# A change to a kernel

A Trainium2 kernel in Tile for eight cores. Each change is traced through the code before it is run; then its result is given, and at the end why.

## The inputs

From the reference program:

~~~python
D_MODEL = 2048
BATCH = 1
SEQ = 256
DEPTH = 1
CHUNK = 64
MEM_LEN = 256
Q_BLOCK = 128
TOKEN_BLOCK = 128
EPS = 1e-6
ROPE_THETA = 10000.0
A_WIDTH = D_MODEL // 2
A_HEADS = 8
A_HEAD_DIM = A_WIDTH // A_HEADS
IDX_HEADS = 16
IDX_DIM = 64
TOP_K_MAX = 256
POOL_WIDTH = D_MODEL // 4
POOL_WINDOWS = (2, 4, 8, 16)
POOL_GROUP = POOL_WIDTH // 4
M_WIDTH = D_MODEL // 4
M_HEADS = 4
M_HEAD_DIM = M_WIDTH // M_HEADS
IN_SPLITS = (A_WIDTH, A_WIDTH, A_WIDTH, IDX_HEADS * IDX_DIM, IDX_DIM, IDX_HEADS, POOL_WIDTH, M_WIDTH)
IN_WIDTH = 3 * A_WIDTH + IDX_HEADS * IDX_DIM + IDX_DIM + IDX_HEADS + POOL_WIDTH + M_WIDTH
MIX_WIDTH = A_WIDTH + POOL_WIDTH + M_WIDTH
PEER_HEADS = 8
N_KEYS = 128
N_EXPERTS = N_KEYS * N_KEYS
PEER_TOPK = 16
PEER_KEY_DIM = 256
kernel_name = 'hybrid_dsa_pool_mem_peer_block'
_drawn_inputs = setup_float32
def setup_float32(seed: int = 0) -> dict:
    key = jax.random.key(0)
    ks = jax.random.split(key, 20)
    f32 = jnp.float32
    def nrm(k, shape, scale):
        return jax.random.normal(k, shape, f32) * scale
    def gain(k, shape):
        return 1.0 + 0.02 * jax.random.normal(k, shape, f32)
    L = DEPTH
    return {
        'x': jax.random.normal(ks[0], (BATCH, SEQ, D_MODEL), f32),
        'mem': jax.random.normal(ks[1], (BATCH, MEM_LEN, D_MODEL), f32),
        'attn_norm_gain': gain(ks[2], (L, D_MODEL)),
        'w_in': nrm(ks[3], (L, D_MODEL, IN_WIDTH), D_MODEL ** -0.5),
        'q_norm_gain': gain(ks[4], (L, A_HEAD_DIM)),
        'k_norm_gain': gain(ks[5], (L, A_HEAD_DIM)),
        'pool_w': nrm(ks[6], (L, len(POOL_WINDOWS), POOL_GROUP, POOL_GROUP), POOL_GROUP ** -0.5),
        'pool_scale': gain(ks[7], (L, POOL_WIDTH)),
        'mem_norm_gain': gain(ks[8], (L, D_MODEL)),
        'w_mem_kv': nrm(ks[9], (L, D_MODEL, 2 * M_WIDTH), D_MODEL ** -0.5),
        'mq_norm_gain': gain(ks[10], (L, M_HEAD_DIM)),
        'mk_norm_gain': gain(ks[11], (L, M_HEAD_DIM)),
        'w_out': nrm(ks[12], (L, MIX_WIDTH, D_MODEL), MIX_WIDTH ** -0.5),
        'ffn_norm_gain': gain(ks[13], (L, D_MODEL)),
        'peer_w_q': nrm(ks[14], (L, D_MODEL, PEER_HEADS * PEER_KEY_DIM), D_MODEL ** -0.5),
        'peer_sub_keys_1': nrm(ks[15], (L, N_KEYS, PEER_KEY_DIM // 2), (PEER_KEY_DIM // 2) ** -0.5),
        'peer_sub_keys_2': nrm(ks[16], (L, N_KEYS, PEER_KEY_DIM // 2), (PEER_KEY_DIM // 2) ** -0.5),
        'peer_u': nrm(ks[17], (L, N_EXPERTS, D_MODEL), D_MODEL ** -0.5),
        'peer_v': nrm(ks[18], (L, N_EXPERTS, D_MODEL), 0.5),
    }
def setup_float32(seed=0):
    import zlib
    import numpy as np
    out = dict(_drawn_inputs(seed))
    spreads = {}
    factors = {'q_norm_gain': 14.053,
     'k_norm_gain': 11.666,
     'mem_norm_gain': 6.411,
     'mq_norm_gain': 6.713,
     'mk_norm_gain': 7.367,
     'pool_scale': 8.0,
     'ffn_norm_gain': 5.012}
    for name, (base, spread) in spreads.items():
        noise = np.random.default_rng([zlib.crc32(name.encode()), seed]).standard_normal(out[name].shape)
        drawn = base * np.exp(spread * noise) if base else spread * noise
        out[name] = jnp.asarray(drawn.astype(out[name].dtype))
    for name, factor in factors.items():
        out[name] = (out[name] * factor).astype(out[name].dtype)
    return out
def setup_inputs():
    return {k: jnp.asarray(v).astype(jnp.bfloat16) for k, v in setup_float32(0).items()}
~~~

## The kernel

This version passes the check below.

~~~python
import numpy as np
import concourse.bass as bass
from concourse import mybir
from concourse.alu_op_type import AluOpType as A
BF = mybir.dt.bfloat16
F16 = mybir.dt.float16
F32 = mybir.dt.float32
U32 = mybir.dt.uint32
AF = mybir.ActivationFunctionType
X = mybir.AxisListType.X
GROUPS = [list(range(8))]
C8 = ("core_a", "core_b", "hbm")
C4 = ("core_a", "core_b")
NEG = -1.0e30
EPS = 1e-6
def input_shard_spec():
    return {
        "w_out": (None, None, C8),
        "w_mem_kv": (None, None, C8),
        "peer_w_q": (None, None, C8),
        "peer_u": (None, C8, None),
        "peer_v": (None, C8, None),
        "ffn_norm_gain": (None, C8),
        "pool_w": (None, C4, None, None),
        "pool_scale": (None, C4),
    }
def _tables():
    pos = np.arange(256, dtype=np.float32)
    def cs(half):
        inv = (np.float32(10000.0) ** (-np.arange(half, dtype=np.float32) / np.float32(half))).astype(np.float32)
        ang = (pos[:, None] * inv[None, :]).astype(np.float32)
        c, s = np.cos(ang), np.sin(ang)
        return np.concatenate([c, c], 1), np.concatenate([-s, s], 1)
    c1, s1 = cs(64)
    c2, s2 = cs(32)
    def tok(t):
        return np.ascontiguousarray(t.reshape(2, 128, -1).transpose(1, 0, 2)).astype(np.float32)
    rope_i = tok(np.concatenate([c2, s2], 1))
    rope_q = tok(np.concatenate([c1, s1], 1))
    band = np.zeros((4, 256, 256), np.float32)
    for g, w in enumerate((2, 4, 8, 16)):
        for t2 in range(256):
            lo = max(t2 + 1 - w, 0)
            band[g, lo:t2 + 1, t2] = 1.0 / (t2 + 1 - lo)
            band[g, t2, t2] -= 1.0
    chunk = np.arange(256) // 64
    causal = np.where(chunk[None, :] <= chunk[:, None], 0.0, NEG).astype(np.float32)
    cm = np.zeros((8, 32, 256), np.float32)
    for c in range(8):
        for tt in range(2):
            cm[c, tt * 16:(tt + 1) * 16] = causal[tt * 128 + c * 16: tt * 128 + (c + 1) * 16]
    ib = np.zeros((8, 128, 24), np.float32)
    ib[:, :, 0:16] = np.arange(16)
    for c in range(8):
        ib[c, :, 16] = 16 * c
        ib[c, :, 17] = c % 2
        ib[c, :, 18] = 1 - c % 2
        ib[c, :, 19] = 1 if c < 4 else 0
        ib[c, :, 20] = 0 if c < 4 else 1
    sel = np.zeros((128, 2, 32), np.float32)
    for p in range(128):
        for j in range(2):
            sel[p, j, j * 16 + p % 16] = 1
    return rope_i, rope_q, band.astype(np.float16), cm, ib, sel
def kernel(tc, ins, outs):
    nc = tc.nc
    out = outs[0]
    ri_np, rq_np, band_np, cm_np, ib_np, sel_np = _tables()
    ri_d = nc.inline_tensor(ri_np, name="ri_tab")
    rq_d = nc.inline_tensor(rq_np, name="rq_tab")
    band_d = nc.inline_tensor(band_np, name="band_tab")
    cm_d = nc.inline_tensor(cm_np, name="cm_tab")
    ib_d = nc.inline_tensor(ib_np, name="ib_tab")
    sel_d = nc.inline_tensor(sel_np, name="sel_tab")
    pid = nc.sync.partition_id()
    pair = pid // 2
    pid_v = nc.vector.partition_id()
    pid_s = nc.scalar.partition_id()
    V, S, P, T = nc.vector, nc.scalar, nc.gpsimd, nc.tensor
    dma = nc.sync.dma_start
    def after(i, j):
        tc.add_manual_dep(i.ins, j.ins.name, mybir.DependencyInfo(mybir.DependencyClass.Sync, mybir.DependencyReason.DATA), reason="pace the DMA queue")
    x = ins["x"][0]
    mem = ins["mem"][0]
    w_in = ins["w_in"][0].rearrange("(k p) c -> p k c", p=128)
    w_mem = ins["w_mem_kv"][0].rearrange("(p k) c -> p k c", p=128)
    w_out = ins["w_out"][0].rearrange("(k p) c -> p k c", p=128)
    w_q = ins["peer_w_q"][0].rearrange("(R m j t) c -> m R j (t c)", R=8, m=8, j=16)
    pu_ = ins["peer_u"][0].rearrange("(a p) d -> p a d", p=128)
    pq_ = ins["peer_u"][0].rearrange("(a b i) (q d) -> a q i b d", b=4, i=32, q=4)
    pv_ = ins["peer_v"][0].rearrange("(a p) d -> p a d", p=128)
    S.preload_act_table_set("natural_log_exp_and_others")
    keep = tc.alloc_tile_pool(name="keep", bufs=1)
    k = keep
    idf = k.tile([128, 128], F32, name="idf")
    P.memset(idf[:], 1.0)
    P.affine_select(out=idf[:], in_=idf[:], pattern=[[-1, 128]], compare_op=A.is_equal, fill=0.0, base=0, channel_multiplier=1)
    idb = k.tile([128, 128], BF, name="idb")
    V.tensor_copy(idb[:], idf[:])
    idh = k.tile([128, 128], F16, name="idh")
    V.tensor_copy(idh[:], idf[:])
    epst = k.tile([128, 1], F32, name="epst")
    V.memset(epst[:], EPS)
    ones = k.tile([128, 1], BF, name="ones")
    V.memset(ones[:], 1.0)
    onesb = k.tile([8, 128], BF, name="onesb")
    V.memset(onesb[:], 1.0)
    onesf = k.tile([128, 128], F32, name="onesf")
    V.memset(onesf[:], 1.0)
    UT = k.tile([128, 16, 2048], BF, name="UT")
    kT = k.tile([128, 2, 128], F32, name="kT")
    x2T = k.tile([128, 2, 256], F32, name="x2T")
    rstd_t = k.tile([128, 2], F32, name="rstd_t")
    fl = k.tile([128, 24], F32, name="fl")
    rbc = k.tile([128, 256], BF, name="rbc")
    gx = k.tile([128, 3, 256], BF, name="gx")
    hn = k.tile([128, 16, 256], BF, name="hn")
    ps = tc.alloc_tile_pool(name="ps", bufs=1, space=bass.MemoryType.PSUM)
    def pA(shape, dt=F32, name="pA"):
        return ps.tile(shape, dt, name=name, tag="A", bufs=4)
    PE, ACT, DVE, POOL = mybir.EngineType.PE, mybir.EngineType.Activation, mybir.EngineType.DVE, mybir.EngineType.Pool
    def pR(shape, dt=F32):
        return ps.tile(shape, dt, name="pR", tag="R", bufs=4)
    e = tc.alloc_tile_pool(name="early", bufs=1)
    def et(shape, dt, name, tag=None, bufs=1):
        return e.tile(shape, dt, name=name, tag=tag or name, bufs=bufs)
    class Exchange:
        def __init__(self, bufs, sems, stream=None):
            self.ctx = tc.collective(replica_groups=GROUPS, shared_outs=bufs, sems=sems, stream=stream)
            self.cc = self.ctx.__enter__()
            self.sems = list(self.cc.sems)
        def send(self, parts, **kw):
            sem = self.sems.pop(0)
            inc = 0
            for dst, src, rp, ra in parts:
                inc += self.cc.remote_dma_broadcast_einops(dst, src, remote_sem=sem, **({"repeat": rp} if rp else {"rearrange": ra}), **kw)
            self.cc.wait_inc(sem, inc, acquire=[p[0] for p in parts])
            if self.ctx:
                self.ctx.__exit__(None, None, None)
                self.ctx = None
        def gather(self, dst, src, pattern, **kw):
            self.send([(dst, src, pattern, None)], **kw)
    rc = et([128, 2, 256], F32, "rc")
    mask = et([128, 2, 256], BF, "mask")
    wz = et([128, 256], BF, "wz")
    V.memset(wz[:], 0.0)
    grow = et([32, 128], BF, "grow")
    V.memset(grow[:], 0.0)
    dma(out=grow[0:16, :], in_=ins["attn_norm_gain"][0].rearrange("(k p) -> k p", p=128))
    pdma = nc.gpsimd.dma_start
    xt = et([128, 2, 2048], BF, "xt", "s")
    wA = et([128, 16, 208], BF, "wA", "wA")
    def load_wA(q4):
        dma(out=wA[:, 4 * q4:4 * q4 + 4, 0:128], in_=w_in[:, 4 * q4:4 * q4 + 4, bass.ds(pid * 128 + 3072, 128)])
        dma(out=wA[:, 4 * q4:4 * q4 + 4, 128:208], in_=w_in[:, 4 * q4:4 * q4 + 4, 4096:4176])
    for q4 in range(4):
        if q4 == 2:
            load_wA(0)
        dma(out=xt[:, :, q4 * 512:q4 * 512 + 512], in_=x.rearrange("(j p) d -> p j d", p=128)[:, :, q4 * 512:q4 * 512 + 512])
    for q4 in range(1, 4):
        load_wA(q4)
    rope_i = et([128, 2, 128], F32, "rope_i")
    dma(out=rope_i[:], in_=ri_d[:, :, :])
    mt = [et([128, 2048], BF, f"m{j}", f"m{j}") for j in range(2)]
    for j in range(2):
        dma(out=mt[j][:], in_=mem[j * 128:(j + 1) * 128, :])
    wM = et([128, 16, 128], BF, "wM")
    dma(out=wM[:], in_=w_mem)
    wk_ = et([128, 16, 128], BF, "wk_", "wk_")
    dma(out=wk_[:], in_=w_in[:, :, bass.ds(pid * 128 + 1024, 128)])
    sel = et([128, 2, 32], F32, "sel")
    pdma(out=sel[:], in_=sel_d[:, :, :])
    dma(out=fl[:], in_=ib_d[bass.ds(pid, 1), :, :].rearrange("o p f -> (o p) f"))
    gmb = et([128, 16], BF, "gmb")
    pdma(out=gmb[:], in_=ins["mem_norm_gain"][0].rearrange("(p k) -> p k", k=16))
    cm = et([32, 256], F32, "cm")
    dma(out=cm[:], in_=cm_d[bass.ds(pid, 1), :, :].rearrange("o p f -> (o p) f"))
    grow2 = et([32, 128], BF, "grow2")
    V.memset(grow2[:], 0.0)
    gf = et([128, 2], BF, "gf")
    pdma(out=gf[:], in_=ins["ffn_norm_gain"][0].rearrange("(p t) -> p t", t=2))
    pdma(out=grow2[2:3, :], in_=ins["pool_scale"][:, :])
    pdma(out=grow2[3:4, :], in_=ins["mq_norm_gain"][:, :])
    pdma(out=grow2[4:5, :], in_=ins["mk_norm_gain"][:, :])
    rope = et([128, 2, 256], F32, "rope")
    dma(out=rope[:], in_=rq_d[:, :, :])
    gb = et([128, 2, 128], BF, "gb")
    for i, nme in enumerate(("q_norm_gain", "k_norm_gain")):
        dma(out=gb[:, i, :], in_=ins[nme][:, :].to_broadcast([128, 128]))
    band = et([128, 2, 256], F16, "band")
    dma(out=band[:], in_=band_d[bass.ds(pair, 1), :, :].rearrange("o (k p) f -> p (o k) f", p=128))
    pw = et([128, 128], BF, "pw")
    dma(out=pw[:], in_=ins["pool_w"][0, 0])
    wD = et([128, 16, 128], BF, "wD")
    ex1 = Exchange([rc[:], mask[:]], 3)
    order_ = tc.manual_schedule(engines={PE, ACT, DVE, POOL})
    order_.__enter__()
    def copy_scaled(dst, src, scale):
        S.activation(dst, src, AF.Copy, scale=scale)
    def fill(n):
        w = pR([128, 256])
        for _ in range(n):
            T.matmul(w[:], wz[:, 0:128], wz[:], start=True, stop=True)
    fill(14)
    gT = et([128, 32], F32, "gT")
    gtp = pR([128, 32], BF)
    T.transpose(gtp[:], grow[:, :], idb[0:32, 0:32])
    V.tensor_copy(gT[:, 0:16], gtp[:, 0:16])
    ss4 = et([128, 2, 2], F32, "ss4")
    junk = et([128, 2, 1024], BF, "junk", "xf")
    def sq_x(j, hf):
        S.activation(junk[:, hf, :], xt[:, j, hf * 1024:hf * 1024 + 1024], AF.Square, accum_out=ss4[:, j, hf:hf + 1])
    xp = et([128, 16, 256], BF, "xp", "xhi")
    whi, wlo = (UT[:, 2 * i:2 * i + 2, :].rearrange("p a b -> p (a b)")[:, 0:3328].rearrange("p (k c) -> p k c", k=16) for i in range(2))
    wfull = UT[:, 4:8, :].rearrange("p a b -> p (a b)").bitcast(F32)[:, 0:3328].rearrange("p (k c) -> p k c", k=16)
    tps = [pA([128, 4, 256], BF) for _ in range(4)]
    def tp_x(q4):
        for kk in range(4):
            c = q4 * 4 + kk
            for j in range(2):
                T.transpose(tps[q4][:, kk, j * 128:(j + 1) * 128], xt[:, j, c * 128:(c + 1) * 128], idb[:])
    zA = [pR([128, 208]) for _ in range(2)]
    def zmm(w, q4, first=False, last=False):
        for kk in range(4):
            c = q4 * 4 + kk
            for j in range(2):
                T.matmul(zA[j][:], xp[:, c, j * 128:(j + 1) * 128], w[:, c, :], start=(first and kk == 0), stop=(last and kk == 3))
    def copy_x(q4, eng):
        eng(xp[:, 4 * q4:4 * q4 + 4, :], tps[q4][:])
    def split_w(q4, n):
        for c in range(4 * q4, 4 * q4 + 4):
            V.tensor_scalar(out=whi[:, c, :], in0=wA[:, c, :], scalar1=gT[:, c:c + 1], scalar2=None, op0=A.mult)
        for c in range(4 * q4, 4 * q4 + 4):
            if c < 4 * q4 + n:
                V.scalar_tensor_tensor(out=wlo[:, c, :], in0=wA[:, c, :], scalar=gT[:, c:c + 1], in1=whi[:, c, :], op0=A.mult, op1=A.subtract)
            else:
                P.tensor_tensor(out=wfull[:, c, :], in0=wA[:, c, :], in1=gT[:, c:c + 1].to_broadcast([128, 208]), op=A.mult)
                P.tensor_tensor(out=wlo[:, c, :], in0=wfull[:, c, :], in1=whi[:, c, :], op=A.subtract)
    for q4 in range(4):
        tp_x(q4)
        fill(3)
    copy_x(0, S.copy)
    copy_x(1, S.copy)
    split_w(0, 2)
    copy_x(2, V.tensor_copy)
    copy_x(3, V.tensor_copy)
    split_w(1, 3)
    split_w(2, 3)
    split_w(3, 3)
    for j, hf in ((0, 0), (1, 0), (0, 1), (1, 1)):
        sq_x(j, hf)
    zmm(whi, 0, True)
    zmm(wlo, 0)
    for q4 in (1, 2):
        zmm(whi, q4)
        zmm(wlo, q4)
    zmm(whi, 3)
    zmm(wlo, 3, last=True)
    fill(9)
    qkT = et([64, 3, 256], F32, "qkT")
    rts = []
    for j in range(2):
        z3 = zA[j][:, 0:192].rearrange("p (h d) -> p h d", h=3)
        c2, sa, sb_ = (rope_i[:, j, a:b].unsqueeze(1).to_broadcast([128, 3, b - a]) for a, b in ((0, 64), (64, 96), (96, 128)))
        r = et([128, 3, 64], F32, "ri", "rq", 2)
        t2 = et([128, 3, 64], F32, "ti", "tq2", 2)
        rts.append(r)
        V.tensor_tensor(out=r[:], in0=z3, in1=c2, op=A.mult)
        V.tensor_tensor(out=t2[:, :, 0:32], in0=z3[:, :, 32:64], in1=sa, op=A.mult)
        V.tensor_tensor(out=t2[:, :, 32:64], in0=z3[:, :, 0:32], in1=sb_, op=A.mult)
        V.tensor_tensor(out=r[:], in0=r[:], in1=t2[:], op=A.add)
    def inverse(ss, nm):
        lnm = et([128, 2], F32, nm + "ln")
        r = et([128, 2], F32, nm + "r")
        S.activation(lnm[:], ss, AF.Ln, scale=1.0 / 2048, bias=epst[:])
        S.activation(r[:], lnm[:], AF.Exp, scale=-0.5)
        return lnm, r
    def block_scale(ss, nm):
        tot = pR([128, 2])
        T.matmul(tot[:], onesf[:], ss, start=True, stop=True)
        sums = et([128, 3], F32, nm + "sum")
        lns = et([128, 1], F32, nm + "lns")
        s = et([128, 1], F32, nm + "s")
        S.activation(sums[:, 0:2], tot[:], AF.Copy, accum_out=sums[:, 2:3])
        S.activation(lns[:], sums[:, 2:3], AF.Ln, scale=1.0 / (256 * 2048), bias=epst[:])
        S.activation(s[:], lns[:], AF.Exp, scale=-0.5)
        return lns, s
    ssx = et([128, 2], F32, "ssx")
    P.tensor_tensor(out=ssx[:], in0=ss4[:, :, 0], in1=ss4[:, :, 1], op=A.add)
    wMg = et([128, 16, 128], F16, "wMg")
    for q4 in range(4):
        sl = slice(4 * q4, 4 * q4 + 4)
        P.tensor_tensor(out=wMg[:, sl, :], in0=wM[:, sl, :], in1=gmb[:, sl].unsqueeze(2).to_broadcast([128, 4, 128]), op=A.mult)
    lnx, rx = inverse(ssx[:], "sx")
    dg = et([128, 2, 128], F32, "dg", "wk")
    for j in range(2):
        copy_scaled(dg[:, j, :], idf[:], rx[:, j:j + 1])
    wi = et([128, 2, 2], F32, "wi")
    for j in range(2):
        S.copy(wi[:, j, :], zA[j][:, bass.ds(pid_s * 2 + 192, 2)])
    for j in range(2):
        tq = pR([64, 3, 128])
        for h in range(2):
            T.transpose(tq[:, h, :], rts[j][:, h, :], idf[:])
        T.matmul(tq[:, 2, :], rts[j][:, 2, :], dg[:, j, :], start=True, stop=True)
        V.tensor_copy(qkT[:, :, j * 128:(j + 1) * 128], tq[:])
        fill(1)
    ssm = et([128, 2], F32, "ssm")
    def sq_mem(j):
        S.activation(UT[:, 14 + j, :], mt[j][:], AF.Square, accum_out=ssm[:, j:j + 1])
    sq_mem(0)
    lnsx, sx = block_scale(ssx[:], "sx")
    fill(6)
    gs = et([128, 16], F32, "gs")
    copy_scaled(gs[:], gT[:, 0:16], sx[:])
    xf = et([128, 16, 256], F16, "xf", "xf")
    def xf_act(c):
        copy_scaled(xf[:, c, :], tps[c // 4][:, c % 4, :], gs[:, c:c + 1])
    def xf_dve(c):
        return V.tensor_scalar(out=xf[:, c, :], in0=tps[c // 4][:, c % 4, :], scalar1=gs[:, c:c + 1], scalar2=None, op0=A.mult)
    def scaled_eps(lnm, lns, nm):
        d = et([128, 2], F32, nm + "d")
        P.tensor_tensor(out=d[:], in0=lnm[:], in1=lns[:].to_broadcast([128, 2]), op=A.subtract)
        rv = et([128, 2], F32, nm + "v")
        S.activation(rv[:], d[:], AF.Exp, scale=-0.5)
        em = et([128, 2], F32, nm + "e")
        S.activation(em[:], d[:], AF.Exp)
        P.tensor_scalar(out=em[:], in0=em[:], scalar1=EPS, scalar2=None, op0=A.mult)
        return em, rv
    spart = et([128, 2, 256], F32, "spart")
    for j in range(2):
        raw = [pR([128, 256]) for _ in range(2)]
        for h in (1, 0):
            T.matmul(raw[h][:], qkT[:, h, j * 128:(j + 1) * 128], qkT[:, 2, :], start=True, stop=True)
        r1 = et([128, 256], F32, "r1", "zs", 2)
        S.activation(r1[:], raw[1][:], AF.Relu)
        V.tensor_scalar(out=spart[:, j, :], in0=raw[0][:], scalar1=0.0, scalar2=wi[:, j, 0:1], op0=A.max, op1=A.mult)
        V.scalar_tensor_tensor(out=spart[:, j, :], in0=r1[:], scalar=wi[:, j, 1:2], in1=spart[:, j, :], op0=A.mult, op1=A.add)
        ex1.send([(rc[:, j, :], spart[:, j, :], None, "R (S p) f -> S (R p) f")])
        for c in (2 * j, 2 * j + 1):
            xf_act(c)
    for c in range(4, 12):
        d = xf_dve(c)
        if c == 8:
            gate = d
    for c in range(12, 16):
        xf_act(c)
    epsx, rvx = scaled_eps(lnx, lnsx, "ex")
    tpm = []
    def tp_m(q4):
        tp = pA([128, 4, 256], BF)
        tpm.append(tp)
        for kk in range(4):
            c = q4 * 4 + kk
            for j in range(2):
                T.transpose(tp[:, kk, j * 128:(j + 1) * 128], mt[j][:].rearrange("t (p k) -> t k p", k=16)[:, c, :], idb[:])
    mf = [et([128, 8, 256], BF, f"mf{i}", t) for i, t in enumerate(("wA", "mf1"))]
    def proj(act, w, between=None, bank=pR):
        z = bank([128, 2, 128])
        for j in range(2):
            if j and between:
                between()
            for c in range(16):
                T.matmul(z[:, j, :], act(c)[:, j * 128:(j + 1) * 128], w[:, c, :], start=(c == 0), stop=(c == 15))
        return z
    def xfc(c):
        return xf[:, c, :]
    def inv_rms(z, em, nm):
        ss = et([128, 2], F32, nm + "ss")
        rs = et([128, 2], F32, nm + "rs")
        for j in range(2):
            jk = et([128, 128], F32, "jk", "jk", 1)
            S.activation(jk[:], z[:, j, :], AF.Square, accum_out=ss[:, j:j + 1])
        for j in range(2):
            S.activation(rs[:, j:j + 1], ss[:, j:j + 1], AF.Ln, scale=1.0 / 128, bias=em[:, j:j + 1])
        S.activation(rs[:], rs[:], AF.Exp, scale=-0.5)
        return rs
    def to_T(src, dst, scale=None, dve=False):
        tq = pR([128, 256], F16)
        for j in range(2):
            T.transpose(tq[:, j * 128:(j + 1) * 128], src[:, j, :], idh[:])
        if dve and scale is None:
            V.tensor_copy(dst, tq[:])
        elif dve:
            V.tensor_scalar(out=dst, in0=tq[:], scalar1=scale, scalar2=None, op0=A.mult)
        elif scale is None:
            S.copy(dst, tq[:])
        else:
            copy_scaled(dst, tq[:], scale)
    SC = 128.0 ** -0.5
    def mf_act(q4):
        S.copy(mf[q4 // 2][:, 4 * (q4 % 2):4 * (q4 % 2) + 4, :], tpm[q4][:])
    def mf_dve(q4):
        V.tensor_copy(mf[q4 // 2][:, 4 * (q4 % 2):4 * (q4 % 2) + 4, :], tpm[q4][:])
    tp_m(0)
    mf_act(0)
    sq_mem(1)
    zk_ = pR([128, 2, 128])
    def k_proj(j, cs):
        for c in cs:
            T.matmul(zk_[:, j, :], xf[:, c, j * 128:(j + 1) * 128], wk_[:, c, :], start=(c == 0), stop=(c == 11))
    seen = [0, 1, 2, 3, 4, 5, 12, 13, 6, 7, 14, 15, 8, 9, 10, 11]
    k_proj(0, seen[:10])
    gtp = pR([128, 32], BF)
    T.transpose(gtp[:], grow2[:, :], idb[0:32, 0:32])
    V.tensor_copy(gT[:, 16:32], gtp[:, 0:16])
    V.tensor_copy(gT[:, 16:18], gf[:])
    tp_m(1)
    mf_dve(1)
    k_proj(0, seen[10:])
    scp = pR([32, 256])
    for j in range(2):
        T.matmul(scp[:], sel[:, j, :], rc[:, j, :], start=(j == 0), stop=(j == 1))
    sc = et([32, 256], F32, "sc")
    arrived = V.tensor_tensor(out=sc[:], in0=scp[:], in1=cm[:], op=A.add)
    for q4 in (2, 3):
        tp_m(q4)
        mf_act(q4)
    k_proj(1, seen)
    wqv = et([128, 2, 16, 128], BF, "wqv", "s")
    wqkv = {"q": wqv[:, 0], "k": wk_[:], "v": wqv[:, 1]}
    dma(out=wqkv["q"], in_=w_in[:, :, bass.ds(pid * 128, 128)])
    chain = []
    chain.append(dma(out=wD[:], in_=w_in[:, :, bass.ds(pair * 128 + 4176 + (pid % 2) * 512, 128)]))
    for hf in range(2):
        chain.append(dma(out=wqkv["v"][:, hf * 8:hf * 8 + 8, :], in_=w_in[:, hf * 8:hf * 8 + 8, bass.ds(pid * 128 + 2048, 128)]))
    wo = et([128, 16, 256], BF, "wo", "xhi")
    for hf in range(2):
        chain.append(dma(out=wo[:, hf * 8:hf * 8 + 8, :], in_=w_out[:, hf * 8:hf * 8 + 8, :]))
    wq = et([128, 8, 512], BF, "wq", "xlo")
    wq_first = [dma(out=wq[:, m, :], in_=w_q[m]) for m in range(2)]
    xc = et([128, 2, 256], BF, "xc")
    chain.append(dma(out=xc[:], in_=x.rearrange("(j p) d -> p j d", p=128)[:, :, bass.ds(pid * 256, 256)]))
    keyn = et([128, 2, 128], BF, "keyn")
    chain.append(dma(out=keyn[:, 0, :], in_=ins["peer_sub_keys_1"][0]))
    chain.append(dma(out=keyn[:, 1, :], in_=ins["peer_sub_keys_2"][0]))
    un = []
    def load_uq(a):
        t = keep.tile([128, 2048], BF, name="un", tag="un", bufs=4)
        un.append(t)
        return [dma(out=t[32 * q:32 * q + 32, :].rearrange("p (b d) -> p b d", b=4), in_=pq_[a, q]) for q in range(4)]
    ropeA = et([128, 2, 2, 128], F32, "ropeA")
    ropeB = et([128, 2, 2, 128], F32, "ropeB")
    def rope_tables(i):
        P.tensor_tensor(out=ropeA[:, i], in0=rope[:, :, 0:128], in1=gb[:, i, :].unsqueeze(1).to_broadcast([128, 2, 128]), op=A.mult)
        P.tensor_tensor(out=ropeB[:, i, :, 0:64], in0=rope[:, :, 128:192], in1=gb[:, i, 64:128].unsqueeze(1).to_broadcast([128, 2, 64]), op=A.mult)
        P.tensor_tensor(out=ropeB[:, i, :, 64:128], in0=rope[:, :, 192:256], in1=gb[:, i, 0:64].unsqueeze(1).to_broadcast([128, 2, 64]), op=A.mult)
    rope_tables(1)
    rope_tables(0)
    rs1 = inv_rms(zk_, epsx, "k")
    zs = et([128, 2, 128], F32, "zs", "zs", 2)
    for j in range(2):
        copy_scaled(zs[:, j, :], zk_[:, j, :], rs1[:, j:j + 1])
    lnm, rvm = inverse(ssm[:], "sm")
    epsn = et([128, 2], F32, "epsn")
    S.activation(epsn[:], lnm[:], AF.Exp)
    P.tensor_scalar(out=epsn[:], in0=epsn[:], scalar1=EPS, scalar2=None, op0=A.mult)
    P.tensor_tensor(out=rvm[:], in0=rvm[:], in1=fl[:, 20:21].to_broadcast([128, 2]), op=A.mult)
    gkf = et([128, 1], F32, "gkf")
    P.tensor_tensor(out=gkf[:], in0=gT[:, 20:21], in1=fl[:, 19:20], op=A.mult)
    kh = et([128, 2, 128], F16, "kh")
    r = et([128, 2, 128], F32, "rq", "rq", 2)
    t2 = et([128, 2, 128], F32, "tq2", "tq2", 2)
    P.tensor_tensor(out=r[:], in0=zs[:], in1=ropeA[:, 1], op=A.mult)
    P.tensor_tensor(out=t2[:, :, 0:64], in0=zs[:, :, 64:128], in1=ropeB[:, 1, :, 0:64], op=A.mult)
    P.tensor_tensor(out=t2[:, :, 64:128], in0=zs[:, :, 0:64], in1=ropeB[:, 1, :, 64:128], op=A.mult)
    P.tensor_tensor(out=kh[:], in0=r[:], in1=t2[:], op=A.add)
    khT = et([128, 256], F16, "khT")
    zM = proj(lambda c: mf[c // 8][:, c % 8, :], wMg, bank=pA)
    kvr = et([128, 8, 256], F16, "kvr", "wk_")
    amr = et([128, 8, 256], BF, "amr", "wA")
    pmr = et([128, 8, 256], BF, "pmr", "mf1")
    plr = et([128, 8, 256], BF, "plr", "m0")
    ex2 = Exchange([kvr[:], plr[:], amr[:], pmr[:]], 4, "b")
    rsk = inv_rms(zM, epsn, "km")
    kn = et([128, 2, 128], F16, "kn")
    vmz = et([128, 2, 128], F16, "vmz")
    for j in range(2):
        copy_scaled(kn[:, j, :], zM[:, j, :], rsk[:, j:j + 1])
    for j in range(2):
        copy_scaled(vmz[:, j, :], zM[:, j, :], rvm[:, j:j + 1])
    kmz = et([128, 256], F16, "kmz")
    kv = et([128, 256], F16, "kv")
    zq_ = proj(xfc, wqkv["q"])
    to_T(kn, kmz[:], gkf[:])
    m8 = et([32, 8], F32, "m8")
    wk = et([32, 256], F32, "wk")
    cur = sc
    for it in range(8):
        d = V.max(out=m8[:], in_=cur[:])
        if it == 1:
            early = d
        if it == 5:
            late = d
        if it < 7:
            V.match_replace(out=wk[:], in_to_replace=m8[:], in_values=cur[:], imm_value=-3.0e38)
            cur = wk
    bias = et([32, 256], BF, "bias")
    chosen = V.tensor_scalar(out=bias[:], in0=sc[:], scalar1=m8[:, 7:8], scalar2=NEG, op0=A.is_lt, op1=A.mult)
    ex1.send([(mask[:, j, :], bias[j * 16:(j + 1) * 16, :], "R p f -> S (R p) f", None) for j in range(2)])
    kv_sum = P.tensor_tensor(out=kv[:], in0=kmz[:], in1=vmz[:].rearrange("p j d -> p (j d)"), op=A.add)
    ex2.gather(kvr[:], kv[:], "R p f -> S p R f")
    class Attend:
        def __init__(self, qTt, kTt, val, rsc, use_mask):
            self.q, self.k, self.v, self.rsc, self.m = qTt, kTt, val, rsc, use_mask
            self.lg, self.pb, self.ex = [], [], []
        def logits(self):
            for j in range(2):
                lg = pR([128, 256])
                self.lg.append(lg)
                T.matmul(lg[:], self.q[:, j * 128:(j + 1) * 128], self.k, start=True, stop=not self.m)
            for j in range(2):
                if self.m:
                    T.matmul(self.lg[j][:], idb[:], mask[:, j, :], start=False, stop=True)
        def exps(self, js=(0, 1)):
            for j in js:
                mx = et([128, 1], F32, "mx", "mx", 4)
                V.tensor_reduce(out=mx[:], in_=self.lg[j][:], axis=X, op=A.max)
                V.tensor_scalar(out=mx[:], in0=mx[:], scalar1=self.rsc[:, j:j + 1], scalar2=-1.0, op0=A.mult, op1=A.mult)
                pe = et([128, 256], BF, "pe", "pe", 4)
                sm = et([128, 1], F32, "sm", "sm", 4)
                S.activation(pe[:], self.lg[j][:], AF.Exp, scale=self.rsc[:, j:j + 1], bias=mx[:], accum_out=sm[:])
                self.ex.append((pe, sm))
        def norms(self, js=(0, 1)):
            for j in js:
                pe, sm = self.ex[j]
                V.reciprocal(sm[:], sm[:])
                pb = et([128, 256], BF, "pb", "pb", 4)
                V.tensor_scalar(out=pb[:], in0=pe[:], scalar1=sm[:], scalar2=None, op0=A.mult)
                self.pb.append(pb)
        def transposed(self):
            self.pT = et([128, 2, 256], BF, "pT", "rq", 2)
            for j in range(2):
                tp = pR([128, 2, 128], BF)
                for kk in range(2):
                    T.transpose(tp[:, kk, :], self.pb[j][:, kk * 128:(kk + 1) * 128], idb[:])
                V.tensor_copy(self.pT[:, :, j * 128:(j + 1) * 128], tp[:])
        def out(self):
            o = pR([128, 256])
            for kk in range(2):
                T.matmul(o[:], self.v[:, kk * 128:(kk + 1) * 128], self.pT[:, kk, :], start=(kk == 0), stop=(kk == 1))
            return o
    qh = et([128, 2, 128], F16, "qh")
    r = et([128, 2, 128], F32, "rq", "rq", 2)
    t2 = et([128, 2, 128], F32, "tq2", "tq2", 2)
    V.tensor_tensor(out=r[:], in0=zq_[:], in1=ropeA[:, 0], op=A.mult)
    V.tensor_tensor(out=t2[:, :, 0:64], in0=zq_[:, :, 64:128], in1=ropeB[:, 0, :, 0:64], op=A.mult)
    V.tensor_tensor(out=t2[:, :, 64:128], in0=zq_[:, :, 0:64], in1=ropeB[:, 0, :, 64:128], op=A.mult)
    V.tensor_tensor(out=qh[:], in0=r[:], in1=t2[:], op=A.add)
    qhT = et([128, 256], F16, "qhT")
    rsq = inv_rms(zq_, epsx, "q")
    P.tensor_scalar(out=rsq[:], in0=rsq[:], scalar1=SC, scalar2=None, op0=A.mult)
    vt = et([128, 2, 128], BF, "vt")
    def d_tile(a):
        V.transpose(UT[:, a, :].bitcast(F32).rearrange("p (m b i) -> p b m i", m=8, b=4), un[a][:].bitcast(F32).rearrange("p (b r m j) -> p b m r j", r=2, m=8, b=4))
    def load_wq(ms):
        return [dma(out=wq[:, m, :], in_=w_q[m]) for m in ms]
    def gated(loads, by):
        for d in loads:
            after(d, by)
    gated(chain[:3], gate)
    gated(chain[3:5], early)
    gated(wq_first, late)
    gated(chain[5:], chosen)
    gated(load_wq(range(2, 8)), chosen)
    zD = proj(xfc, wD, lambda: to_T(kh, khT[:], dve=True), pA)
    ut = et([128, 2, 128], F16, "ut")
    for j in range(2):
        copy_scaled(ut[:, j, :], zD[:, j, :], rvx[:, j:j + 1])
    rsm = inv_rms(zD, epsx, "qm")
    rsmv = et([128, 2], F32, "rsmv")
    irv = et([128, 2], F32, "irv")
    V_d = et([128, 2], F32, "vd")
    P.tensor_tensor(out=V_d[:], in0=lnx[:], in1=lnsx[:].to_broadcast([128, 2]), op=A.subtract)
    S.activation(irv[:], V_d[:], AF.Exp, scale=0.5)
    P.tensor_tensor(out=rsmv[:], in0=rsm[:], in1=irv[:], op=A.mult)
    P.tensor_scalar(out=rsmv[:], in0=rsmv[:], scalar1=SC, scalar2=None, op0=A.mult)
    qmT = et([128, 256], F16, "qmT")
    main = Attend(qhT, khT[:], vt[:].rearrange("p j d -> p (j d)"), rsq, True)
    to_T(qh, qhT[:], dve=True)
    zV = pA([128, 2, 128])
    def v_proj(j, cs):
        for c in cs:
            T.matmul(zV[:, j, :], xf[:, c, j * 128:(j + 1) * 128], wqkv["v"][:, c, :], start=(c == 0), stop=(c == 15))
    v_proj(0, range(8))
    main.logits()
    main.exps()
    v_proj(0, range(8, 16))
    dps = pA([128, 256])
    for j in range(2):
        T.matmul(dps[:], ut[:, j, :], band[:, j, :], start=(j == 0), stop=(j == 1))
    dT = et([128, 256], BF, "dT")
    V.tensor_copy(dT[:], dps[:])
    to_T(ut, qmT[:], gT[:, 19:20], dve=True)
    v_proj(1, range(8))
    pps = pA([128, 256])
    T.matmul(pps[:], pw[:], dT[:], start=True, stop=True)
    v_proj(1, range(8, 16))
    pl = et([128, 256], BF, "pl")
    copy_scaled(pl[:], pps[:], gT[:, 18:19])
    ex2.gather(plr[:], pl[:], "R p f -> S p R f")
    def warm(n):
        w = pA([128, 256])
        for _ in range(n):
            T.matmul(w[:], wz[:, 0:128], wz[:], start=True, stop=True)
    kmT = et([128, 256], F16, "kmT")
    vm = et([128, 256], F16, "vm")
    S.copy(kmT[:], kvr[:, bass.ds(pid_s // 2, 1), :].rearrange("p o f -> p (o f)"))
    S.copy(vm[:], kvr[:, bass.ds(pid_s // 2 + 4, 1), :].rearrange("p o f -> p (o f)"))
    for j in range(2):
        copy_scaled(vt[:, j, :], zV[:, j, :], rvx[:, j:j + 1])
    side = Attend(qmT, kmT[:], vm[:], rsmv, False)
    main.norms()
    main.transposed()
    side.logits()
    o = main.out()
    am = et([128, 256], BF, "am")
    am_copy = S.copy(am[:], o[:])
    ex2.gather(amr[:], am[:], "R p f -> S p R f")
    side.exps()
    hxb = et([128, 16, 256], BF, "hxb", "xf")
    hx = [hxb[:, 8 * ct:8 * ct + 8, :] for ct in range(2)]
    sqrow = et([1, 2, 256], BF, "sqrow", "sc")
    sq8 = et([8, 2, 256], BF, "sq8")
    ex3 = Exchange([hx[ct][:, 4 * q:4 * q + 4, :] for ct in range(2) for q in range(2)] + [sq8[:], gx[:]], 6)
    def mixed(c):
        if c < 8:
            return amr[:, c, :]
        if c < 12:
            return plr[:, 2 * (c - 8), :]
        return pmr[:, 2 * (c - 12) + 1, :]
    z2 = [pA([128, 256]) for _ in range(2)]
    def z2_part(ct, cs):
        for c in cs:
            T.matmul(z2[ct][:], wo[:, c, ct::2], mixed(c), start=False, stop=(c == 15))
    for ct in range(2):
        for j in range(2):
            T.matmul(z2[ct][:, j * 128:(j + 1) * 128], xc[:, j, ct::2], idb[:], start=(j == 0), stop=False)
    for h in range(2):
        tp = pR([128, 128], BF)
        T.transpose(tp[:], keyn[:, h, :], idb[:])
        S.copy(kT[:, h, :], tp[:])
    warm(3)
    side.norms()
    side.transposed()
    z2_part(0, range(8, 12))
    o = side.out()
    pm = et([128, 256], BF, "pm")
    pm_sum = V.tensor_copy(pm[:], o[:])
    ex2.gather(pmr[:], pm[:], "R p f -> S p R f")
    gated(load_uq(0), am_copy)
    gated(load_uq(1), pm_sum)
    z2_part(1, range(8, 12))
    for ct in range(2):
        z2_part(ct, range(8))
    for ct in range(2):
        z2_part(ct, range(12, 16))
    d_tile(0)
    sqp = pR([1, 256])
    for ct in range(2):
        hs = et([128, 256], BF, "hs", "pe", 4)
        V.tensor_scalar(out=hs[:], in0=z2[ct][:], scalar1=gT[:, 16 + ct:17 + ct], scalar2=None, op0=A.mult)
        sq = et([128, 256], BF, "sq", "pb", 4)
        S.activation(sq[:], z2[ct][:], AF.Square)
        T.matmul(sqp[:], ones[:, 0:1], sq[:], start=(ct == 0), stop=(ct == 1))
        for q in range(2):
            ex3.gather(hx[ct][:, 4 * q:4 * q + 4, :], hs[64 * q:64 * q + 64, :], "R (m j) f -> S (R j) m f", sizes={"m": 4})
    for ct in range(2):
        V.tensor_copy(x2T[:, ct, :], z2[ct][:])
    V.tensor_copy(sqrow[:, 0], sqp[:])
    sent = V.scalar_tensor_tensor(out=sqrow[:, 1], in0=sqp[:], scalar=1.0, in1=sqrow[:, 0], op0=A.mult, op1=A.subtract)
    ex3.gather(sq8[:], sqrow[:], "R p h f -> S (R p) h f")
    flow = []
    def paced(d, kb):
        left, n = 768, len(flow)
        while n and left > 0:
            n -= 1
            left -= flow[n][1]
        after(d, flow[n - 1][0] if n else sent)
        flow.append((d, kb))
    def flow_u(a):
        for d in load_uq(a):
            paced(d, 128)
    for a in range(2, 9):
        flow_u(a)
    d_tile(1)
    def hxc(c):
        return hx[c // 8][:, c % 8, :]
    pqT = et([128, 2, 256], F32, "pqT", "rope")
    zp = [pR([128, 256]) for _ in range(2)]
    for cs in (range(4), range(4, 8), range(8, 12), range(12, 16)):
        for h in range(2):
            for c in cs:
                T.matmul(zp[h][:], wq[:, c % 8, c // 8 * 256 + h * 128:c // 8 * 256 + (h + 1) * 128], hxc(c), start=(c == 0), stop=(c == 15))
        if cs[0] != 4:
            continue
        sb = pR([128, 256])
        for h in range(2):
            T.matmul(sb[:], onesb[:], sq8[:, h, :], start=(h == 0), stop=(h == 1))
        st = pR([128, 2])
        for j in range(2):
            for h in range(2):
                T.matmul(st[:, j:j + 1], sq8[:, h, j * 128:(j + 1) * 128], ones[0:8, 0:1], start=(h == 0), stop=(h == 1))
    rl = et([128, 256], F32, "rl", "rope_i")
    S.activation(rl[:], sb[:], AF.Ln, scale=1.0 / 2048, bias=epst[:])
    S.activation(rbc[:], rl[:], AF.Exp, scale=-0.5)
    for h in range(2):
        S.copy(pqT[:, h, :], zp[h][:])
    for eng, i, c0, c1 in ((V, 0, 0, 4), (P, 1, 4, 8), (V, 0, 4, 8), (V, 1, 0, 4)):
        eng.tensor_tensor(out=hn[:, 8 * i + c0:8 * i + c1, :], in0=hx[i][:, c0:c1, :], in1=rbc[:].unsqueeze(1).to_broadcast([128, c1 - c0, 256]), op=A.mult)
    for a in range(2, 8):
        d_tile(a)
    Sk = keep.tile([128, 4, 128], F32, name="Sk")
    zs2 = [pR([128, 2, 128]) for _ in range(2)]
    for h in range(2):
        for j in range(2):
            T.matmul(zs2[j][:, h, :], pqT[:, h, j * 128:(j + 1) * 128], kT[:, h, :], start=True, stop=True)
    for j in range(2):
        S.copy(Sk[:, 2 * j:2 * j + 2, :], zs2[j][:])
    S.activation(rstd_t[:], st[:], AF.Ln, scale=1.0 / 2048, bias=epst[:])
    S.activation(rstd_t[:], rstd_t[:], AF.Exp, scale=-0.5)
    e.release()
    l = tc.alloc_tile_pool(name="late", bufs=1)
    def lt(shape, dt, name, tag=None, bufs=1):
        return l.tile(shape, dt, name=name, tag=tag or name, bufs=bufs)
    Vt = lt([128, 16, 2048], BF, "Vt")
    def flow_v(a):
        paced(dma(out=Vt[:, a, :], in_=pv_[:, a, :]), 512)
    flow_v(0)
    for a in (9, 10, 11):
        flow_u(a)
    for a in range(1, 4):
        flow_v(a)
    flow_u(12)
    TI = 2
    NG = 16 // TI
    io2 = lt([128, 128, TI], BF, "io2")
    P.iota(io2[:], pattern=[[1, 128], [0, TI]], base=0, channel_multiplier=0, allow_small_or_imprecise_dtypes=True)
    io1 = lt([128, 16, TI], BF, "io1")
    P.iota(io1[:], pattern=[[1, 16], [0, TI]], base=0, channel_multiplier=0, allow_small_or_imprecise_dtypes=True)
    vals = lt([128, 4, 16], F32, "vals")
    idx = lt([128, 4, 16], U32, "idx")
    def top16(pairs, values=None):
        ws = []
        for v, i, s in pairs:
            V.max(out=v[:, 0:8], in_=s)
        for v, i, s in pairs:
            w = lt([128, s.shape[-1]], F32, "t16", f"t16_{s.shape[-1]}", len(pairs))
            ws.append(w)
            V.match_replace(out=w[:], in_to_replace=v[:, 0:8], in_values=s, imm_value=-3.0e38)
        for (v, i, s), w in zip(pairs, ws):
            V.max(out=v[:, 8:16], in_=w[:])
        if values:
            values()
        for (v, i, s), w in zip(pairs, ws):
            V.max_index(out=i[:, 0:8], in_max=v[:, 0:8], in_values=s)
            V.max_index(out=i[:, 8:16], in_max=v[:, 8:16], in_values=w[:])
    cand = lt([128, 2, 112], F32, "cand", "cand")
    cv = lt([128, 2, 16], F32, "cv")
    ci = lt([128, 2, 16], U32, "ci")
    def candidates():
        for j in range(2):
            for r0, r1, n, o in ((0, 4, 16, 0), (4, 16, 4, 64)):
                sh = [128, r1 - r0, n]
                P.tensor_tensor(out=cand[:, j, o:o + (r1 - r0) * n].rearrange("p (a b) -> p a b", b=n), in0=vals[:, 2 * j, r0:r1].unsqueeze(2).to_broadcast(sh), in1=vals[:, 2 * j + 1, 0:n].unsqueeze(1).to_broadcast(sh), op=A.add)
    top16([(vals[:, g, :], idx[:, g, :], Sk[:, g, :]) for g in range(4)], candidates)
    XO = lt([128, 3, 2, 16], BF, "XO")
    nm = lt([128, 2], F32, "nm")
    zs_ = lt([128, 2], F32, "zsum")
    eg = lt([128, 2, 16], F32, "eg")
    idf2 = lt([128, 4, 16], BF, "idf2")
    def scale_top():
        for j in range(2):
            P.tensor_scalar(out=nm[:, j:j + 1], in0=cv[:, j, 0:1], scalar1=rstd_t[:, j:j + 1], scalar2=-1.0, op0=A.mult, op1=A.mult)
        P.tensor_copy(idf2[:], idx[:])
    top16([(cv[:, j, :], ci[:, j, :], cand[:, j, :]) for j in range(2)], scale_top)
    idv = idf2[:].rearrange("p (j h) r -> p h j r", h=2)
    ru = lt([128, 4, 32], U32, "ru", "t16_128", 4)
    rw = lt([128, 4, 32], F32, "rw", "t16_128", 4)
    rw4 = lt([128, 32], F32, "rw4")
    rf = lt([128, 2, 32], BF, "rf")
    cif = ci[:].rearrange("p j k -> p (j k)")
    for n, (v, op) in enumerate(((4, A.logical_shift_right), (2, A.logical_shift_right), (12, A.bitwise_and), (3, A.bitwise_and))):
        V.tensor_scalar(out=ru[:, n], in0=cif, scalar1=v, scalar2=None, op0=op)
    V.tensor_copy(rw[:], ru[:])
    V.scalar_tensor_tensor(out=rf[:, 0], in0=rw[:, 1], scalar=-12.0, in1=rw[:, 0], op0=A.add, op1=A.max)
    V.scalar_tensor_tensor(out=rw4[:], in0=rw[:, 1], scalar=16.0, in1=rw[:, 2], op0=A.is_lt, op1=A.mult)
    V.tensor_tensor(out=rf[:, 1], in0=rw4[:], in1=rw[:, 3], op=A.add)
    d_tile(8)
    eq = lt([128, 64, 16], BF, "eq", "cand")
    V.tensor_tensor(out=eq[:], in0=rf[:].rearrange("p h k -> p (h k)").unsqueeze(2).to_broadcast([128, 64, 16]), in1=io1[:, :, 0].unsqueeze(1).to_broadcast([128, 64, 16]), op=A.is_equal)
    for h in range(2):
        eq4 = eq[:, h * 32:h * 32 + 32, :].rearrange("p (j k) r -> p j k r", j=2)
        P.tensor_tensor(out=eq4, in0=eq4, in1=idv[:, h].unsqueeze(2).to_broadcast([128, 2, 16, 16]), op=A.mult)
    d_tile(9)
    flow_u(13)
    d_tile(10)
    flow_u(14)
    with nc.allow_low_precision("one non-zero integer below 128 per sum"):
        V.tensor_reduce(out=XO[:, 0:2].rearrange("p h j k -> p (h j k)"), in_=eq[:], axis=X, op=A.add)
    def gate_values():
        for j in range(2):
            S.activation(eg[:, j, :], cv[:, j, :], AF.Exp, bias=nm[:, j:j + 1], scale=rstd_t[:, j:j + 1], accum_out=zs_[:, j:j + 1])
        V.reciprocal(zs_[:], zs_[:])
        for j in range(2):
            P.tensor_scalar(out=XO[:, 2, j, :], in0=eg[:, j, :], scalar1=zs_[:, j:j + 1], scalar2=None, op0=A.mult)
    Hg = lt([128, 16, 256], BF, "Hg")
    Gt = lt([128, 16, 256], BF, "Gt")
    O1 = lt([128, 256 // TI, 16, TI], BF, "O1")
    gxf = lt([128, 16], F32, "gxf")
    gx0 = lt([128, 256], BF, "gx0")
    O2s = {}
    def exchange_choices():
        xos = lt([16, 3, 256], BF, "xos", "cand")
        xop = pA([16, 3, 256], BF)
        for a in (0, 1, 2):
            for j in range(2):
                T.transpose(xop[:, a, j * 128:(j + 1) * 128], XO[:, a, j, :], idb[:])
        ready = S.copy(xos[:], xop[:])
        ex3.gather(gx[:], xos[:], "R k a t -> S (R k) a t")
        d = dma(out=Vt[:, 4, :], in_=pv_[:, 4, :])
        after(d, ready)
        flow.append((d, 512))
        flow_u(15)
        for a in range(5, 16):
            flow_v(a)
    def tg(ap, g0, g1, n):
        return ap[:, g0 * TI:g1 * TI].rearrange("p (g t) -> p g t", t=TI).unsqueeze(2).to_broadcast([128, g1 - g0, n, TI])
    HG = 128 // TI
    def make_o1(j):
        o = O1[:, HG * j:HG * j + HG]
        V.tensor_tensor(out=o, in0=io1[:].unsqueeze(1).to_broadcast([128, HG, 16, TI]), in1=tg(gx0, HG * j, HG * j + HG, 16), op=A.is_equal)
        if j:
            gate_o1(j, range(4))
    def gate_o1(j, us, eng=P):
        for u in us:
            g0 = HG * j + HG // 4 * u
            o = O1[:, g0:g0 + HG // 4]
            eng.tensor_tensor(out=o, in0=o, in1=tg(gx[:, 2, :], g0, g0 + HG // 4, 16), op=A.mult)
    def o2_difference(u):
        un_o2(u)
        P.tensor_tensor(out=O2s[u], in0=io2[:].unsqueeze(1).to_broadcast([128, NG, 128, TI]), in1=tg(gx[:, 1, :], u * NG, (u + 1) * NG, 128), op=A.subtract)
    def o2_one_hot(u):
        S.activation(O2s[u], O2s[u], AF.Relu, scale=-1.0, bias=1.0)
    def o2_tokens(u, ts):
        for t in ts:
            S.activation(O2s[u][:, t // TI, :, t % TI], io2[:, :, 0], AF.Abs, scale=-1.0, bias=gxf[:, t:t + 1])
    def un_o2(u):
        O2s[u] = keep.tile([128, 2048], BF, name="un", tag="un", bufs=4)[:].rearrange("p (g b t) -> p g b t", g=NG, t=TI)
    def make_o2(u):
        if u == 3:
            un_o2(u)
        else:
            O2s[u] = lt([128, NG, 128, TI], BF, "O2", "O2", 3)[:]
        V.tensor_tensor(out=O2s[u], in0=io2[:].unsqueeze(1).to_broadcast([128, NG, 128, TI]), in1=tg(gx[:, 1, :], u * NG, (u + 1) * NG, 128), op=A.is_equal)
    def gates(u):
        g = pA([128, 32, 16])
        for t in range(32):
            tt = u * 32 + t
            T.matmul(g[:, t, :], O2s[tt // 16][:, (t % 16) // TI, :, t % TI], O1[:, tt // TI, :, tt % TI], start=True, stop=True)
        S.copy(Gt[:, :, u * 32:u * 32 + 32], g[:].rearrange("p t a -> p a t"))
    def experts(a, z=None, cs=range(16)):
        z = z or pR([128, 256])
        for c in cs:
            w = UT[:, a, :].rearrange("p (m e t) -> p t m e", m=8, t=2)[:, c // 8, c % 8]
            T.matmul(z[:], w, hn[:, c, :], start=(c == 0), stop=(c == 15))
        return z
    def gelu(a, z):
        S.activation(Hg[:, a, :], z[:], AF.Gelu)
    AT = Hg
    def weigh(j, a4):
        sl = (slice(None), slice(4 * a4, 4 * a4 + 4), slice(128 * j, 128 * j + 128))
        V.tensor_tensor(out=AT[sl], in0=Hg[sl], in1=Gt[sl], op=A.mult)
    def step(a):
        gelu(a, experts(a))
    for a in range(6):
        step(a)
    gate_values()
    for a in range(6, 9):
        step(a)
    d_tile(11)
    step(9)
    exchange_choices()
    for a in (12, 13, 14):
        d_tile(a)
    un_o2(6)
    P.tensor_copy(gxf[:], gx[:, 1, 96:112])
    o2_difference(7)
    V.tensor_scalar(out=gx0[:], in0=gx[:, 0, :], scalar1=fl[:, 16:17], scalar2=None, op0=A.subtract)
    make_o1(0)
    step(10)
    o2_tokens(6, range(8))
    gate_o1(0, range(4))
    for u in range(4):
        make_o2(u)
    d_tile(15)
    V.tensor_scalar(out=O2s[7], in0=O2s[7], scalar1=0.0, scalar2=None, op0=A.is_equal)
    step(11)
    o2_tokens(6, range(8, 16))
    step(12)
    o2_one_hot(6)
    step(13)
    gates(0)
    for u in (4, 5):
        make_o2(u)
    step(14)
    gates(1)
    z15 = experts(15, None, range(8))
    gates(3)
    gates(2)
    gelu(15, experts(15, z15, range(8, 16)))
    for a4 in range(4):
        weigh(0, a4)
    flat = UT[:].rearrange("p a b -> p (a b)")
    used = [0]
    def spot(w):
        a = flat[:, used[0]:used[0] + 8 * w].rearrange("p (r f) -> p r f", r=8)
        used[0] += 8 * w
        return a
    def words(w):
        return spot(2 * w).rearrange("p r f -> p (r f)").bitcast(F32)
    turned = words(64).rearrange("p (j b i t) -> p j b i t", j=2, b=4, t=2)
    x2t = words(64).rearrange("p (j c) -> p j c", j=2)
    for ct in range(2):
        V.transpose(turned[:, :, :, :, ct], x2T[:, ct, :].rearrange("p (j b i) -> p j b i", j=2, b=4))
    for a in range(4):
        for b in range(4):
            dma(out=x2t[32 * b:32 * b + 32, :, 64 * a:64 * a + 64], in_=turned[32 * a:32 * a + 32, :, b].rearrange("p j i t -> p j (i t)"))
    make_o1(1)
    def more_gates(u):
        gates(u)
        if u == 7:
            for a4 in range(4):
                weigh(1, a4)
    for u in range(8, 16):
        make_o2(u)
    behind = {5: 4, 8: 5, 11: 6, 14: 7}
    ov = out[0].rearrange("(j p) (r f) -> p j r f", p=128, r=8)
    pieces = [(0, [(0, 64), (64, 64), (128, 64), (192, 64)]), (1, [(0, 64)]), (1, [(64, 64)]), (1, [(128, 64)]), (1, [(192, 32)]), (1, [(224, 32)])]
    widths = [sum(c[1] for c in cols) for _, cols in pieces]
    yin, yrs, fins = ([spot(w) for w in widths] for _ in range(3))
    own = lt([128, 8], F32, "own")
    V.tensor_scalar(out=own[:], in0=fl[:, 0:8], scalar1=16.0, scalar2=fl[:, 16:17], op0=A.mult, op1=A.is_equal)
    x2m = words(32).rearrange("p (r f) -> p r f", r=8)
    V.tensor_tensor(out=x2m, in0=own[:].unsqueeze(2).to_broadcast([128, 8, 32]), in1=x2t[:, 1, 224:256].unsqueeze(1).to_broadcast([128, 8, 32]), op=A.mult)
    ex4 = Exchange([t for w in zip(yrs, fins) for t in w], 2 * len(pieces))
    last = len(pieces) - 1
    def finish(n):
        j, cols = pieces[n]
        w, c0 = widths[n], cols[0][0]
        ys = lt([128, w], F32, "ys", "cand")
        yo = lt([128, w], BF, "yo", "yo", 2)
        parts = yrs[n].rearrange("p r f -> p f r")
        if n == last:
            with nc.allow_low_precision("the output's own precision"):
                V.tensor_reduce(out=yo[:], in_=parts, axis=X, op=A.add)
        else:
            V.tensor_reduce(out=ys[:], in_=parts, axis=X, op=A.add)
            V.tensor_tensor(out=yo[:], in0=ys[:], in1=x2t[:, j, c0:c0 + w], op=A.add)
        ex4.gather(fins[n], yo[:], "R p f -> S p R f")
        dma(out=ov[:, j, :, c0:c0 + w], in_=fins[n])
    for n, (j, cols) in enumerate(pieces):
        c0 = cols[0][0]
        bank = pA if n else pR
        zy = [bank([128, 8, wd]) for _, wd in cols]
        for a in range(16):
            for z, (f0, wd) in zip(zy, cols):
                rhs = Vt[:, a, :].rearrange("p (s f) -> p s f", s=8)[:, :, f0:f0 + wd]
                T.matmul(z[:], AT[:, a, j * 128:(j + 1) * 128], rhs, start=(a == 0), stop=(a == 15))
            if n == 0 and a in behind:
                more_gates(behind[a])
        for z, (f0, wd) in zip(zy, cols):
            if n == last:
                V.tensor_tensor(out=yin[n], in0=z[:], in1=x2m, op=A.add)
            else:
                S.copy(yin[n][:, :, f0 - c0:f0 - c0 + wd], z[:])
        ex4.send([(yrs[n], yin[n], None, "R p S f -> S p R f")])
        if n:
            finish(n - 1)
    finish(last)
    order_.__exit__(None, None, None)
    l.release()
    ps.release()
    keep.release()
~~~

## The check

Each version is built for the chip and then run in the instruction-level simulator with its race detector on. The run must end, and the outputs must be finite and agree with the reference within bounds. A version can fail by a data race, a semaphore race, a deadlock, NaN or inf, wrong values, a read of memory that it has not written, or a refusal by the build. The simulator fills memory that was never written with NaN and refuses most reads of bytes that still belong to an earlier tile. Tile gives a tile its slot at its first write; tiles of one tag take their slots in the order in which the code first writes them, while other ready work may be reordered; a deadlock over slots is found when the kernel is built. The race detector takes semaphore waits and drains, with what follows from them, as order. Queue order serves between TensorE's matmuls and transposes, except in the row-tile case below; on another engine it does not order a compute instruction's write after an earlier compute instruction's read, whatever the distance. It also counts as data races, when nothing orders them, two engines on one PSUM bank and 32-partition quadrant, reads included; two matmuls from different row tiles of one tiling mode into one bank and quadrant; and two Pool instructions in which different Q7 cores both read or both write the same 16 partitions, the cores being counted from each operand's start partition. A wait on an engine's compute instruction covers its earlier compute instructions. Most reads of SBUF or PSUM bytes last written under another tensor's name are refused, padding included.

## Change 1, to the kernel above

~~~diff
--- before.py
+++ after.py
@@ -220,11 +220,10 @@
             for j in range(2):
                 T.transpose(tps[q4][:, kk, j * 128:(j + 1) * 128], xt[:, j, c * 128:(c + 1) * 128], idb[:])
     zA = [pR([128, 208]) for _ in range(2)]
-    def zmm(w, q4, first=False, last=False):
-        for kk in range(4):
-            c = q4 * 4 + kk
+    def zmm(w, cs, first=False, last=False):
+        for i, c in enumerate(cs):
             for j in range(2):
-                T.matmul(zA[j][:], xp[:, c, j * 128:(j + 1) * 128], w[:, c, :], start=(first and kk == 0), stop=(last and kk == 3))
+                T.matmul(zA[j][:], xp[:, c, j * 128:(j + 1) * 128], w[:, c, :], start=(first and i == 0), stop=(last and i == len(cs) - 1))
     def copy_x(q4, eng):
         eng(xp[:, 4 * q4:4 * q4 + 4, :], tps[q4][:])
     def split_w(q4, n):
@@ -236,26 +235,28 @@
             else:
                 P.tensor_tensor(out=wfull[:, c, :], in0=wA[:, c, :], in1=gT[:, c:c + 1].to_broadcast([128, 208]), op=A.mult)
                 P.tensor_tensor(out=wlo[:, c, :], in0=wfull[:, c, :], in1=whi[:, c, :], op=A.subtract)
-    for q4 in range(4):
+    for q4 in range(2):
         tp_x(q4)
-        fill(3)
+        fill(3 - 2 * q4)
     copy_x(0, S.copy)
     copy_x(1, S.copy)
     split_w(0, 2)
-    copy_x(2, V.tensor_copy)
-    copy_x(3, V.tensor_copy)
-    split_w(1, 3)
-    split_w(2, 3)
-    split_w(3, 3)
+    zmm(whi, range(4), True)
+    tp_x(2)
+    tp_x(3)
+    copy_x(2, S.copy)
+    copy_x(3, S.copy)
+    for q4, n in ((1, 2), (2, 2), (3, 4)):
+        split_w(q4, n)
     for j, hf in ((0, 0), (1, 0), (0, 1), (1, 1)):
         sq_x(j, hf)
-    zmm(whi, 0, True)
-    zmm(wlo, 0)
-    for q4 in (1, 2):
-        zmm(whi, q4)
-        zmm(wlo, q4)
-    zmm(whi, 3)
-    zmm(wlo, 3, last=True)
+    zmm(wlo, range(4))
+    zmm(whi, range(4, 8))
+    zmm(wlo, range(4, 7))
+    zmm(whi, range(8, 12))
+    zmm(wlo, (7, 8, 9))
+    zmm(whi, range(12, 16))
+    zmm(wlo, (10, 12, 13, 14, 11, 15), last=True)
     fill(9)
     qkT = et([64, 3, 256], F32, "qkT")
     rts = []
~~~

### Trace

1. Inventory of the diff.
 - `zmm` takes a channel sequence `cs` and derives start and stop from the position `i`. It touches PSUM tiles zA[0] and zA[1] (tag "R"), xp, whi and wlo.
 - The transpose loop covers only q4 = 0 and 1, with fills of `3 - 2 * q4` (tag "R").
 - `zmm(whi, range(4), True)` moves ahead of `tp_x(2)` and `tp_x(3)`, so the zA group opens earlier. tps[2] and tps[3] (tag "A") are written after it.
 - copy_x(2) and copy_x(3) move from DVE to ACT, with xp as destination.
 - split_w counts become (1,2), (2,2), (3,4), which moves wlo columns between DVE and Pool (UT views).
 - The remaining zmm calls use new channel lists.

2. Does every product still enter once? The whi lists are 0–3, 4–7, 8–11 and 12–15, so 16 channels. The wlo lists are 0–3; 4,5,6; 7,8,9; and 10,12,13,14,11,15. Together they are 4+3+3+6 = 16 channels, each of 0..15 once. With j in {0,1}, each zA receives 32 matmuls, as before.

3. Are the start and stop flags right? First trip: c=0, i=0, j=0 gives start on zA[0]; j=1 gives start on zA[1]. Second trip: i=1 has no start. A middle call such as `zmm(wlo, (7, 8, 9))` has first and last both false, so start and stop stay false. The last call has len 6, and i=5, c=15 gives stop on both j. One start and one stop per bank result. `len(cs)` is defined for both range and tuple.

4. Can something clear the zA bits while the group is open? tp_x(2) and tp_x(3) now run inside the group. A PSUM tile is padded to one bank, and the [128,4,256] bf16 tps tile is 2048 bytes, one full bank. The Trainium skill's PSUM page says a transpose or first_mm clears bits only in the bank it writes. zA[0] and zA[1] are live separately from tps, so their banks are untouched. No fill lies between the opening matmul and the stop; `fill(9)` comes after, in its own bank.

5. Tag R order. First writes are now: fill(14), gtp, fill(3), fill(1), zA[0], zA[1], fill(9). Before there were two more fills ahead of zA. zA needs two of four slots. The earlier holders are dead by then: the fills have no reader, and gtp is read by `V.tensor_copy(gT[:, 0:16], gtp[:, 0:16])`, which precedes split_w on DVE. After zA come fill(9) and the first tq, filling four slots; the next `fill(1)` needs a release. fill(9) has no reader, and zA's last readers (the rope multiplies and the `wi` copies) precede the tq loop in code. No slot waits on a later instruction.

6. Tag A order. tps[0..3] are first written in order 0,1,2,3, filling the four slots. The next A tile is `tp_m(0)`, after the xf readers. Unchanged.

7. Deadlock under the manual order of PE, ACT, DVE and POOL. PE: tp_x(0), fill, tp_x(1), fill, then zmm on channels 0–3, which needs copy_x(0) and whi 0–3. ACT's copy_x(0) needs only tp_x(0). DVE's split_w(0) needs gT and wA quarter 0; that load is issued before xt quarter 2, so it depends on nothing here. ACT's copy_x(2) waits on tp_x(2), which is behind that zmm on PE. Does DVE or Pool wait on copy_x(2) before finishing split_w(0)? No: its inputs are wA, gT and whi. The chain DMA → DVE → PE → ACT is acyclic. Later, zmm of channels 8–15 waits on ACT copies, and ACT waits only for tp_x(3), already issued by PE.

8. Split in the new proportions. q4=0, n=2: DVE writes wlo 0,1; Pool 2,3. q4=1: DVE 4,5; Pool 6,7. q4=2: DVE 8,9; Pool 10,11. q4=3, n=4: DVE 12..15, with the Pool branch never taken. Every wlo column has a writer traced before its zmm: wlo 7 in (7,8,9), and 10 and 11 in the last list, come from Pool and precede in code. wfull columns 2,3,6,7,10,11 are each written just before being read. The operands are SBUF at partition 0 with 128 rows, so each Q7 core keeps to its own 16 partitions, and DVE inputs share a quadrant.

9. Are copies on ACT legal and ordered? `S.copy` from a bf16 PSUM tile to bf16 SBUF has the form already used for q4 0 and 1; ScalarE reads any dtype from PSUM, and a bf16 copy through fp32 loses nothing. The xp accessors remain traced, so the later `wo` tile in tag "xhi" waits for zmm's reads.

10. Bank sharing of tps[2] between engines: ACT's copy and DVE's `xf_dve(8..11)` now read the same bank from two engines. Can they overlap? xf_dve takes `gs[:, c:c + 1]`, written by `copy_scaled(gs[:], ...)` on ACT after copy_x(2) in the fixed ACT order. DVE's wait on gs covers ACT's earlier instructions. tps[3] is read by ACT only, in copy_x(3) and xf_act(12..15). While ACT reads tps[2], PE writes tps[3], another bank.

11. sq_x still precedes ssx. junk (tag "xf") still comes before xf, and xt is still read by tp_x and sq_x before tag "s" passes to wqv, whose load depends on those accessors.

12. Values: only the fp32 summation order changes, plus which engine forms some wlo columns. Both forms compute wA·gT minus whi in fp32 and round to bf16. A flip at the top-64 threshold would need a gap near rounding level, so it is unlikely.

13. Weighing: no fault found. The riskiest new access is the pair of transposes placed inside the open zA accumulation, closed by their separate one-bank "A" tiles. Next is DVE's read of tps[2] after ACT's copy, closed by the wait on gs. The forecast is a pass, with a small residue for rounding at the selection threshold.

Verdict before the run: it passes the check (chance of passing: 93 in 100).

### Result

The version passed the check.

## Why change 1 passed

A near version read memory that it had not written, or went out of bounds:

~~~text
concourse.bass_interp.WorkerFailure: Worker process crashed during simulation: 1 (exit code 1), 2 (exit code 1), 3 (exit code 1), 4 (exit code 1), 5 (exit code 1), 6 (exit code 1), 7 (exit code 1), 8 (exit code 1)
Worker 1 raised RuntimeError: Attempt to read data for psum tensor pA_217 (id: 5) accessed memory that's uninitialized
(The other workers' errors are in this exception's `raised`, and on stderr.)
~~~

From that version to this one (the hunks that bear on the fault; one other is left out):

~~~diff
--- before.py
+++ after.py
@@ -240,19 +239,23 @@
         tp_x(q4)
         fill(3 - 2 * q4)
-    for q4 in range(4):
-        copy_x(q4, S.copy)
-    for q4, n in enumerate((2, 2, 2, 4)):
-        split_w(q4, n)
-    zmm(whi, 0, True)
+    copy_x(0, S.copy)
+    copy_x(1, S.copy)
+    split_w(0, 2)
+    zmm(whi, range(4), True)
     tp_x(2)
     tp_x(3)
-    zmm(wlo, 0)
+    copy_x(2, S.copy)
+    copy_x(3, S.copy)
+    for q4, n in ((1, 2), (2, 2), (3, 4)):
+        split_w(q4, n)
     for j, hf in ((0, 0), (1, 0), (0, 1), (1, 1)):
         sq_x(j, hf)
-    for q4 in (1, 2):
-        zmm(whi, q4)
-        zmm(wlo, q4)
-    zmm(whi, 3)
-    zmm(wlo, 3, last=True)
+    zmm(wlo, range(4))
+    zmm(whi, range(4, 8))
+    zmm(wlo, range(4, 7))
+    zmm(whi, range(8, 12))
+    zmm(wlo, (7, 8, 9))
+    zmm(whi, range(12, 16))
+    zmm(wlo, (10, 12, 13, 14, 11, 15), last=True)
     fill(9)
     qkT = et([64, 3, 256], F32, "qkT")
~~~

The easiest place to break is the read of tps[2] and tps[3]. Only `tp_x(0)` and `tp_x(1)` now run in the loop, so `tp_x(2)` and `tp_x(3)` must stand before `copy_x(2, S.copy)` and `copy_x(3, S.copy)`. In the passing version they do, so each ACT copy has a traced writer and Tile orders it after the transposes.

The near version shows what this order prevents. It ran `for q4 in range(4):` with `copy_x(q4, S.copy)` and only afterwards `tp_x(2)` and `tp_x(3)`. The copies of quarters 2 and 3 then had no earlier writer of their PSUM tiles to depend on. The run stopped with "Attempt to read data for psum tensor pA_217 (id: 5) accessed memory that's uninitialized". The message gives the tile's name, pA, but not the quarter or the reader; likely it is the ACT copy of tps[2], the first of the two in ACT's manual order.

The rule is from the check and the message: a PSUM tile must be written before it is read. Dependencies follow the order in which the code traces accesses, so a read traced before its writer gets no wait.

The new channel lists are sound: whi and wlo each enter 16 times, with one start and one stop per zA tile.

On a chip. No chip run of this version is shown, and a pass in the simulator leaves that open.

The trace in hindsight. The forecast was right. Step 7 decided it, with "ACT's copy_x(2) waits on tp_x(2)": this holds because the transposes are traced first, though the step treats it as a deadlock question and does not name the unwritten-read risk that the near version hit. Step 13 ranks the open zA accumulation as riskiest and misses that place.

Recounted: step 2's wlo lists give 4+3+3+6 = 16, step 3's single start and stop hold, and step 8's wfull columns are 2, 3, 6, 7, 10 and 11. The pass shows, for the simulator, that step 12's doubt about a flip at the selection threshold did not take the outputs out of bounds, and it bears out step 7's finding that there is no cycle. No step rested on left-out lines.

To carry over. When a loop that filled several PSUM tiles is cut short and the remaining fills are moved, check that each moved fill still stands in the code before the first copy of its tile; a read traced before its writer gets no wait and finds memory that was never written or bytes that still belong to an earlier tile.
